# A change to a kernel

A Trainium2 kernel in raw Bass. Each change is traced through the code before it is run; then its result is given, and at the end why.

## The inputs

From the reference program:

~~~python
D_MODEL = 1024
BATCH = 1
SEQ = 512
DEPTH = 2
N_MEM = 256
DN_HEADS = 4
DN_DK = 128
DN_DV = 128
DN_CONV = 4
DN_CHUNK = 64
SWA_HEADS = 8
SWA_KV_HEADS = 2
SWA_DH = 64
WINDOW = 128
XA_HEADS = 4
XA_DH = 128
D_FF = 2816
N_BRANCH = 3
BRANCH_W = 512
DEEPNORM_ALPHA = (2 * DEPTH) ** 0.25
DEEPNORM_BETA = (8 * DEPTH) ** -0.25
LN_EPS = 1e-5
RMS_EPS = 1e-6
NEG_INF = -1e30
IN_SPLITS = (DN_HEADS * DN_DK, DN_HEADS * DN_DK, DN_HEADS * DN_DV, DN_HEADS, DN_HEADS,
             DN_HEADS * DN_DV, SWA_HEADS * SWA_DH, SWA_KV_HEADS * SWA_DH, SWA_KV_HEADS * SWA_DH,
             XA_HEADS * XA_DH, N_BRANCH * D_MODEL)
D_IN = sum(IN_SPLITS)
VALUE_SEGMENTS = (2, 8)
DEPTH_2 = 1
HEAD_DIM = 64
N_SB = 4
N_MOBA = 4
N_FOX = 4
N_DSA = 4
BRANCH_W_2 = 4 * HEAD_DIM
N_BRANCH_2 = 4
Q_BLOCK = 128
MOBA_BLOCK = 256
MOBA_TOPK = 3
MOBA_Q_CHUNK = 32
DSA_TOPK = 256
IDX_HEADS = 8
IDX_DIM = 32
T5_BUCKETS = 32
T5_MAX_DIST = 128
CONV_W = 3
NEG_BIG = -1e30
P_IN = int(sum(IN_SIZES))
def setup_inputs(seed=0):
    out = dict(first_inputs(seed))
    for name, value in second_inputs(seed + 1).items():
        if name != "x":
            out[name + "_2"] = value
    return out
def setup_inputs(seed=0):
    import zlib
    import numpy as np
    out = dict(_drawn_inputs(seed))
    spreads = {}
    factors = {'mem': 5.15,
     'mem_ln_g': 8.0,
     'mem_ln_b': 8.0,
     'dn_norm_w': 8.0,
     'swa_sinks': 8.0,
     'w_mem_kv': 4.245,
     'norm_mix_g_2': 3.235,
     'norm_ffn_g_2': 3.954,
     'norm_final_g_2': 2.852,
     'fox_b_f_2': 7.109,
     'conv_b_2': 7.645}
    for name, (base, spread) in spreads.items():
        noise = np.random.default_rng([zlib.crc32(name.encode()), seed]).standard_normal(out[name].shape)
        drawn = base * np.exp(spread * noise) if base else spread * noise
        out[name] = __import__('jax').numpy.asarray(drawn.astype(out[name].dtype))
    for name, factor in factors.items():
        out[name] = (out[name] * factor).astype(out[name].dtype)
    return out
~~~

## The kernel

This version passes the check below. Parts that the changes do not touch are left out, as marked.

~~~python
import math
from contextlib import ExitStack
import numpy as np
import concourse.bass as bass
from concourse import mybir
F32 = mybir.dt.float32
F32R = mybir.dt.float32r
ALU = mybir.AluOpType
ACT = mybir.ActivationFunctionType
AX = mybir.AxisListType
P = 128
SEQ = 512
NT = SEQ // P
# ... lines 14 to 38 left out
def const_tables():
# ... lines 40 to 54 left out
    for b in (8, 16, 32, 64):
        t[f"low{b}"] = ((c // b % 2 == 1) & (p // b == c // b - 1)).astype(np.float32)
# ... lines 57 to 69 left out
def layout(entries):
    at, out = 0, {}
    for name, n in entries:
        out[name] = (at, n)
        at += n
    return out, at
# ... lines 76 to 87 left out
        self.lane = lane
    def will(self, tensor="", scalar="", vector=""):
        lane = self.lane
        for k, (sem, names) in enumerate(((lane.tensor, tensor), (lane.scalar, scalar), (lane.vector, vector))):
            for name in names.split():
                lane.raised[k] += 1
                self[name] = (sem, lane.raised[k])
        return self
# ... lines 96 to 100 left out
    def tile(self, i):
        return self.f[:, i * P:(i + 1) * P]
# ... lines 103 to 113 left out
        self.hi, self.lo, self.ready, self.pages = [], [], [], []
# ... lines 115 to 117 left out
        h, l, self.ready[i] = part
# ... lines 119 to 121 left out
        h, l, ready = part
# ... lines 123 to 131 left out
class Later:
    def __init__(self, gen):
        self.gen, self.value, self.done, self.ready, self.needs, self.behind = gen, None, False, 0.0, None, None
# ... lines 135 to 139 left out
    def able(self):
        return self.needs is None or self.needs.done
class Flag:
    done = False
def vec(width, n=1):
    return (("V", 0.06 + width / 760),) * n
def act(width, n=1):
    return (("S", 0.2 + width / 1200),) * n
def mat(width, n=1):
    return 0.0017 * width * n
BLOCK_LOAD = (("V", 0.17), ("S", 0.15))
class Pace:
# ... lines 152 to 161 left out
        w.ready, w.behind = self.when(w), None
# ... lines 163 to 218 left out
    def weave(self, gens):
        works = [Later(g) for g in gens]
        while works:
            w = self.next_of(works, self.now + LAG_US) or self.from_queue(self.now + LAG_US)
            if w is None:
# ... lines 224 to 228 left out
def v4(ap):
    return ap.rearrange("p (i c) -> p i c", i=4)
# ... lines 231 to 236 left out
class Memory:
    def __init__(self, nc, ctx, w, x_t, mem_t, consts, params, table, buckets, out):
# ... lines 239 to 259 left out
        self.bank_aps = [ctx.enter_context(nc.psum_tensor(f"bank{i}", [P, 512], F32)) for i in range(8)]
        self.scratch = nc.dram_tensor("bias_rows", (8, P, 640), F32, kind="Internal").ap()
# ... lines 262 to 276 left out
class Order:
    def idle(self, *a, **k):
        pass
    set_constants = load_constants = constants_ready = load_slab = round_slab = rest_slab = idle
    block_matmuls = split_pair = load_x = first_split = first_scale = add_up = norm_scale = norm_rest = norm_keep = idle
    tiles_sum = mean_matmul = centre = square = square_of_sum = ln_exp = preload_ln = idle
    squares_add = mean_of_two = running_sum = fourfold_mean = shift = mean_square = variance = idle
    last_scale = rms_scale = rms_rest = ffn_act = project_out = project_turn = project_kept = idle
    gate_tanh = gate_times = merge_add = merge_part = idle
    turn_weights = copy_weights = values = softmax_max = softmax_exp = softmax_scale = idle
    load_memory = memory_out = memory_turn = memory_kept = idle
    cross_scores = cross_max = cross_exp = cross_scale = window_scores = idle
# ... lines 289 to 295 stand in the diff
    key_scores = key_mask = key_best = key_penalty = fox_logits = fox_negate = fox_sums = fox_row = fox_bias = idle
    conv_taps = gelu_times = write_out = idle
    early_part = early_mean = early_columns = early_fix = early_roots = idle
    def __init__(self, memory):
        self.m = memory
        self.lanes = {k: Lane(memory.lane_sems[k]) for k in LANES}
        self.banks = Stock([Slot(b) for b in memory.bank_aps])
        self.pages = Stock([Slot(f, r) for f, r in memory.page_aps])
        self.bg = Pace()
        self.order = []
        self.freed, self.multiplied = {}, 0
# ... lines 307 to 329 left out
    def product(self, mat, mt, X, n=512, gain=None):
# ... lines 331 to 356 left out
    def split(self, lane, src, *after, n=512):
        h, l = self.pages.take(), self.pages.take()
        k = self.marks(lane).will(scalar="hi", vector="lo")
        self.split_pair(k, src, h, l, after, n)
# ... lines 361 to 381 left out
    def normalised(self, X, tiles, centred, r, r_ready, g, bcol, keep=None, n=512, paced=False, early=None):
        ks = []
        def tail(m):
# ... lines 385 to 388 left out
            if keep is not None:
# ... lines 390 to 414 left out
    def inverse_root(self, k, o, src, eps, scale, after):
        k.will(scalar="ln root")
        self.ln_exp(k, o, src, eps, scale, after)
# ... lines 418 to 421 left out
        k.will(vector="s1 s2 s3 s4 s5 s6 s7")
# ... lines 423 to 426 left out
        k.will(tensor="mean")
# ... lines 428 to 460 left out
        yield from self.normalised(X, self.R, centred, r, r_ready, g, b, keep=kept, paced=True, early=stats.early)
# ... lines 462 to 464 left out
        after = Squares(self, summed=False)
# ... lines 466 to 504 left out
        before = None
# ... lines 506 to 520 left out
    def ffn(self, source, X, up, down, scale, early, after, scaled=None):
# ... lines 522 to 557 left out
    def project(self, mat, mt, X, n=512, product=None):
# ... lines 559 to 564 left out
    def project_n(self, mat, mt, X, width=P, tiles=NT, product=None):
        q, ready = yield from self.project(mat, mt, X, tiles * P, product)
# ... lines 567 to 571 left out
        k.will(scalar="kept")
# ... lines 573 to 576 left out
    def weights_and_values(self, k, rows, L, vs, outs, i, last):
        nk = L // P
        turned = []
        for a, (ap, page, ready) in enumerate(rows):
# ... lines 581 to 594 left out
    def softmax_rows(self, k, rows, L):
        xs = []
        for a, (p, ready, sink) in enumerate(rows):
            xs.append(self.small(5))
            k.will(vector=f"max{a} " + (f"top{a} " if sink is not None else "") + f"neg{a}")
            self.softmax_max(k, a, p, ready, sink, xs[a], L)
        yield 0, (vec(L) + vec(1, 2)) * len(rows), True
        for a, (p, _, sink) in enumerate(rows):
            k.will(scalar=f"exp{a}" + (f" sink{a}" if sink is not None else ""))
            self.softmax_exp(k, a, p, sink, xs[a], L)
        yield 0, (act(L) + act(1)) * len(rows), True
        for a, (p, _, sink) in enumerate(rows):
            k.will(vector=(f"add{a} " if sink is not None else "") + f"recip{a} scaled{a}")
# ... lines 608 to 610 left out
    def prepare_memory(self):
# ... lines 612 to 626 left out
        for l in range(DEPTH):
            for kv, store in ((0, self.mem_k), (4, self.mem_v)):
                store[l] = []
                for h2 in range(2):
                    p = self.pages.take()
                    for a in range(2):
# ... lines 633 to 644 left out
                        k.will(tensor="turned")
                        self.memory_turn(k, q, b)
                        self.pages.give(q, k["turned"])
# ... lines 648 to 654 left out
    def cross_head(self, l, h, q, O):
# ... lines 656 to 662 left out
        for i in range(NT):
# ... lines 664 to 684 left out
    def window_pair(self, l, j, q, kk, v, O):
# ... lines 686 to 689 left out
        for n in range(NT):
# ... lines 691 to 711 left out
        k.will(vector="r0 r1 r2 r3")
# ... lines 713 to 715 left out
        k.will(tensor="rows")
# ... lines 717 to 721 left out
        k.will(scalar="abs exp")
        self.softplus_abs(k, v, work, after)
        yield 0, act(16, 2), True
        k.will(scalar="log", vector="softplus")
# ... lines 726 to 736 left out
        D.will(scalar="be ea", vector="g0 g1 g2 g3")
# ... lines 738 to 741 left out
        D.will(vector="hbe1 be1 nea e0 e1 e2 e3")
# ... lines 743 to 745 left out
        D.will(tensor="sums", scalar="gc eg", vector="ngc beg")
# ... lines 747 to 790 left out
    def head(self, h, D, c, qkv, outs):
        take, give = self.pages.take, self.pages.give
        bank, release = self.banks.take, self.banks.give
# ... lines 794 to 798 left out
        d1, d2, e_ = take(), take(), take()
        k.will(vector="d1 d2 gl", scalar="e a0 b0 t0 a1 b1 t1 a2 b2 t2 a3 b3 t3 egl")
        self.head_decay(k, h, D, c, rows, d1, d2, e_, gl, ktl, egl)
        release(rows, k["e"])
        yield mat(P, 4), vec(SEQ, 2) + vec(4) + act(SEQ) + act(P, 12), False
        b = bank()
        kbe, tke, vb = take(), take(), take()
        k.will(tensor="kturn", vector="kbe tke")
        self.head_turn_keys(k, h, D, c, b, kp, kbe, tke, ktl)
        release(b, k["tke"])
        b = bank()
        k.will(tensor="vturn", vector="vb")
        self.head_turn_values(k, h, D, c, b, vv, vb)
        release(b, k["vb"])
        give(vv, k["vturn"])
        yield 0.9, vec(SEQ, 3), False
        b = bank()
        k.will(tensor="kk", vector="kkd A")
        self.head_keys_keys(k, h, D, c, b, kp, d1)
        release(b, k["kkd"])
        b = bank()
        k.will(tensor="kq", vector="Q qd")
        self.head_keys_queries(k, b, kp, q, d2, e_)
        release(b, k["Q"])
        give(kp, k["kq"])
        give(e_, k["qd"])
# ... lines 825 to 835 stand in the diff
            old = [k["n1"], k["n1t"]]
            k.will(tensor="s1" + (" s2" if lev == 0 else ""), vector="n1t" if lev == 0 else "", scalar="n1")
            self.base_square(k, old, b1, b2, n1, n1t)
            if lev == 0:
# ... lines 840 to 877 stand in the diff
        b = bank()
        k.will(tensor="w", scalar="wt")
        self.head_w(k, b, kbe, xt, wt)
        release(b, k["wt"])
        give(kbe, k["w"])
        yield mat(P, 4), act(SEQ), True
        S, vn, out = take(), take(), bank()
        for i in range(NT):
            b = bank()
            k.will(tensor="new", scalar="vn")
            self.chain_new(k, i, b, xt, vb, wt, S, vn)
            release(b, k["vn"])
            yield mat(P, 2 if i else 1), act(P), True
            k.will(tensor="out")
            self.chain_out(k, i, out, S, q, vn, d2)
            if i < NT - 1:
                b = bank()
                old = k.get("S")
                k.will(tensor="state", vector="S")
                self.chain_state(k, i, old, b, tke, vn, S, egl)
                release(b, k["S"])
                yield mat(P, 3 if i else 2), vec(P), True
        for z in (S, vn, xt, wt, vb, tke, d2, q):
            give(z, k["out"], k["S"])
        o = take()
        k.will(scalar="o")
        self.head_out(k, out, o)
        release(out, k["o"])
# ... lines 906 to 916 left out
        o, ready = outs[h]
# ... lines 918 to 923 left out
        k.will(tensor="sum", scalar="ln")
        self.finish_sum(k, b, q)
        self.banks.give(b, k["ln"])
        k.will(scalar="root")
# ... lines 928 to 930 left out
        k.will(vector="scale times")
# ... lines 932 to 939 left out
    def bias_rows(self):
# ... lines 941 to 944 left out
        for h in range(8):
# ... lines 946 to 949 left out
            b, b2 = self.banks.take(), self.banks.take()
            p, p2 = self.pages.take(), self.pages.take()
            k.will(tensor="rows", scalar="wide narrow")
            self.bias_matmul(k, h, th, o0, o1, b, b2, p, p2)
            self.pages.give(th, k["rows"])
            self.banks.give(b, k["wide"])
            self.banks.give(b2, k["narrow"])
# ... lines 957 to 969 left out
    def stick_breaking(self, jt, q, kk, v, O):
# ... lines 971 to 975 left out
        for a in range(2):
            rows = slice(64 * a, 64 * a + 64)
            zs, ss = [], []
            for i in range(NT):
# ... lines 980 to 991 left out
            for i in range(NT):
# ... lines 993 to 996 left out
            for i in range(NT):
# ... lines 998 to 1003 left out
                yield mat(W * (NT - i + 1) // 2), vec(W) + act(W) + vec(P), i == NT - 1
            k.will(tensor="values")
            self.stick_values(k, a, rows, out, vals, zs)
            for i in range(NT):
# ... lines 1008 to 1015 left out
    def causal_softmax(self, jt, q, kk, vof, bias, O):
# ... lines 1017 to 1021 left out
        for i in range(NT):
            L = (i + 1) * P
            rows = []
            for a in range(2):
# ... lines 1026 to 1031 left out
                if own is not None:
# ... lines 1033 to 1043 left out
    def best_keys(self, ixq, ixk, nar, nar_ready, pen):
# ... lines 1045 to 1047 left out
        for i in range(1, NT):
# ... lines 1049 to 1179 left out
        self.bg.straight(mg.add(1, joined(OS), final=True))
# ... lines 1181 to 1312 left out
        self.bg.straight(mg.add(3, joined(ODS), final=True))
# ... lines 1314 to 1358 left out
        self.eps_ln, self.eps_rms, self.eps_q, self.one, self.eps_4 = (cb[:, i:i + 1] for i in range(5))
# ... lines 1360 to 1372 left out
    def tile(self, m):
        o = self.o
        q = o.pages.take()
        k = o.marks("norm").will(scalar="square")
        o.square(k, q, o.R[m].f[:, :], o.Rt[m], 512)
        self.sq.append((m, q, k["square"]))
        if self.early:
            self.early.tile(m)
        if m == 6:
            o.preload_ln()
# ... lines 1383 to 1421 left out
class Spread(Squares):
# ... lines 1423 to 1425 left out
        self.one, self.shifts = None, []
# ... lines 1427 to 1431 left out
        before = k.get("s")
        k.will(vector="s")
        o.running_sum(k, self.one, m, self.s, before)
        self.one = -1
    def tile(self, m):
        self.add(m)
        if m > 1:
            super().tile(m)
# ... lines 1440 to 1444 left out
    def between(self, m):
        if self.shifts:
            n, at = self.shifts.pop(0)
# ... lines 1448 to 1472 left out
        k.will(tensor="left", scalar="square", vector="variance")
# ... lines 1474 to 1490 left out
class Early:
    def __init__(self, o, number):
        self.o, self.number, self.X, self.count = o, number, Operand(DT), 2
        self.begun, self.fixed, self.end, self.bank = 0, 0, None, None
# ... lines 1495 to 1497 left out
    def tile(self, m):
        o = self.o
        h, l = o.pages.take(), o.pages.take()
        k = o.marks("early").will(scalar="round", vector="rest")
        o.early_part(k, m, self.gain(m), h, l)
        self.X.put(m, (h, l, k["rest"]))
        o.Rt[m] = k["rest"]
# ... lines 1505 to 1513 left out
    def product(self, mat, mt):
        o, at = self.o, self.begun
# ... lines 1516 to 1530 left out
        if self.number is not None:
            part, cols = o.pages.take(), o.small(2)
            k.will(vector="rounded columns", scalar="part")
            o.early_columns(k, self.all_full, self.bank, cols, self.mean, self.k["mean"], part, at)
        k.will(vector="times" if part is None else "times plus")
        o.early_fix(k, b, self.r, self.r_ready, part)
        end = b.full = k["times" if part is None else "plus"]
        if part is not None:
# ... lines 1539 to 1541 left out
        if self.fixed == self.count and self.number is not None:
            o.banks.give(self.bank, end)
# ... lines 1544 to 1553 left out
class EarlyTwice(Early):
# ... lines 1555 to 1565 left out
        self.k.will(vector="roots means")
# ... lines 1567 to 1569 left out
    def product(self, mat, mt):
        o, at = self.o, self.begun
        self.begun += 1
        if self.bank is None:
            self.bank = o.banks.take()
        b = yield from o.product(mat, mt, self.X, gain=(self.bank, self.number, at))
        if at == self.count - 1:
# ... lines 1577 to 1583 left out
        k.will(vector="rounded columns", scalar="part")
        o.early_columns(k, self.all_full, self.bank, cols, self.mean, self.k["means"], part, at, False)
        k.will(vector="times plus bias")
# ... lines 1587 to 1591 left out
        if self.fixed == self.count:
            o.banks.give(self.bank, end)
# ... lines 1594 to 1616 left out
    def add(self, n, O, final=False):
# ... lines 1618 to 1642 left out
        p, ready = self.M[m]
# ... lines 1644 to 1655 left out
    def wait_ge(self, sem, value):
        if self.passed.get(sem.num, 0) < value:
            self.passed[sem.num] = value
            self.e.wait_ge(sem, value)
    def clear(self, slot):
        for sem, value in slot.free:
            self.wait_ge(sem, value)
class Tensor(Engine):
    def four(self, b, f):
        for i in range(NT):
            x, y = f(i)
            last = self.e.matmul(b.tile(i), x, y, start=True, stop=True)
        return last
    def turn(self, b, ap, tiles):
        for i in range(tiles):
            last = self.e.transpose(b.tile(i), ap[:, i * P:(i + 1) * P], self.const("ident"))
        return last
    def constants_ready(self):
        self.wait_ge(self.m.s_cst, 16 * CONST_PARTS)
    def block_matmuls(self, b, s, j, X, kt, n, first, final, signals, gain):
# ... lines 1676 to 1682 left out
        if gain:
            bank, number, at = gain
            two = self.m.gains[:, number * 8 + kt::NGAIN]
            self.clear(bank)
            self.wait_ge(*self.setup["gain_rest"])
            self.e.matmul(bank.f[:, 4 * at:4 * at + 4], hi, two, start=first, stop=False)
            self.e.matmul(bank.f[:, 4 * at:4 * at + 4], lo, two, start=False, stop=final)
# ... lines 1690 to 1692 left out
    def mean_matmul(self, k, b, src, start, stop, after):
# ... lines 1694 to 1696 left out
        self.e.matmul(b.cols(src.shape[1]), self.const("mean"), src, start=start, stop=stop).then_inc(k.lane.tensor, 1)
# ... lines 1698 to 1704 left out
    def project_turn(self, k, q, ready, b, tiles):
        self.clear(b)
        self.wait_ge(*ready)
        self.turn(b, q.f, tiles).then_inc(k.lane.tensor, 1)
    def turn_weights(self, k, a, b, ap, nk, ready):
        self.clear(b)
        self.wait_ge(*ready)
        self.turn(b, ap, nk).then_inc(k.lane.tensor, 1)
# ... lines 1713 to 1715 left out
        for kb, (v, ready, rows) in enumerate(parts):
# ... lines 1717 to 1720 left out
    def memory_turn(self, k, q, b):
        self.clear(b)
        self.wait_ge(*k["out"])
        self.turn(b, q.f, 2).then_inc(k.lane.tensor, 1)
# ... lines 1725 to 1736 left out
    def row_matmul(self, k, b, s, prefix):
        self.clear(b)
        for i in range(NT):
# ... lines 1740 to 1753 left out
    def head_turn_keys(self, k, h, D, c, b, kp, kbe, tke, ktl):
        self.clear(b)
        self.wait_ge(*k["k"])
        self.turn(b, kp.f, NT).then_inc(k.lane.tensor, 1)
    def head_turn_values(self, k, h, D, c, b, vv, vb):
        self.clear(b)
        self.wait_ge(*k["v"])
        self.turn(b, vv.f, NT).then_inc(k.lane.tensor, 1)
    def head_keys_keys(self, k, h, D, c, b, kp, d1):
        self.clear(b)
        self.four(b, lambda i: (kp.tile(i), kp.tile(i))).then_inc(k.lane.tensor, 1)
    def head_keys_queries(self, k, b, kp, q, d2, e_):
# ... lines 1766 to 1772 stand in the diff
    def base_square(self, k, old, b1, b2, n1, n1t):
        self.clear(b1)
        for mark in old:
            self.wait_ge(*mark)
        self.four(b1, lambda i: (n1t.tile(i), n1.tile(i))).then_inc(k.lane.tensor, 1)
# ... lines 1778 to 1803 stand in the diff
        self.wait_ge(*k["xt"])
        self.four(b, lambda i: (kbe.tile(i), xt.tile(i))).then_inc(k.lane.tensor, 1)
    def chain_new(self, k, i, b, xt, vb, wt, S, vn):
        self.clear(b)
        self.wait_ge(*k["xt"])
        self.wait_ge(*k["vb"])
        last = self.e.matmul(b.cols(P), xt.tile(i), vb.tile(i), start=True, stop=i == 0)
        if i:
            self.wait_ge(*k["wt"])
            self.wait_ge(*k["S"])
            last = self.e.matmul(b.cols(P), wt.tile(i), S.cols(P), start=False, stop=True)
        last.then_inc(k.lane.tensor, 1)
    def chain_out(self, k, i, out, S, q, vn, d2):
# ... lines 1817 to 1824 left out
    def chain_state(self, k, i, old, b, tke, vn, S, egl):
        self.clear(b)
        self.wait_ge(*k["tke"])
        self.e.matmul(b.cols(P), tke.tile(i), vn.tile(i), start=True, stop=True).then_inc(k.lane.tensor, 1)
# ... lines 1829 to 1832 left out
    def bias_matmul(self, k, h, th, o0, o1, b, b2, p, p2):
        self.clear(b)
        self.clear(b2)
# ... lines 1836 to 1838 left out
        self.e.matmul(b2.cols(P), th.f[0:33, 0:P], o1.f[0:33, 0:P], start=True, stop=True).then_inc(k.lane.tensor, 1)
# ... lines 1840 to 1845 left out
    def stick_sums(self, k, i, b, zs, ss):
        W = SEQ - i * P
        self.clear(b)
        self.wait_ge(*k[f"part{NT - 1}"])
        last = self.e.matmul(b.cols(W), self.const("ntri"), ss[i].cols(W), start=True, stop=i == NT - 1)
        for j in range(i + 1, NT):
            last = self.e.matmul(b.f[:, (j - i) * P:W], self.const("nones"), ss[j].cols(SEQ - j * P), start=False,
                                 stop=j == NT - 1)
        last.then_inc(k.lane.tensor, 1)
    def stick_values(self, k, a, rows, out, vals, zs):
        self.clear(out)
        self.wait_ge(*k["vals"])
        for i in range(NT):
            self.wait_ge(*k[f"weight{i}"])
            last = self.e.matmul(out.f[rows, i * P:SEQ], vals.f[:, i * P + 64 * a:i * P + 64 * a + 64],
                                 zs[i].cols(SEQ - i * P), start=i == 0, stop=i == NT - 1)
# ... lines 1862 to 1876 left out
    def fox_sums(self, k, b, fl, cc):
        self.clear(b)
        self.wait_ge(*k["softplus"])
        for i in range(NT):
# ... lines 1881 to 1885 left out
class Scalar(Engine):
# ... lines 1887 to 1898 left out
    def constants_ready(self):
# ... lines 1900 to 1903 left out
        self.e.activation(halves(gains)[:, :, 0:NGAIN - 8], halves(own)[:, :, 0:NGAIN - 8], ACT.Copy)
        self.wait_ge(*self.setup["both"])
        self.e.activation(halves(gains)[:, :, NGAIN - 8:NGAIN], halves(self.both), ACT.Copy) \
            .then_inc(self.setup.lane.scalar, 1)
        self.wait_ge(*self.setup["alb"])
    def round_slab(self, s):
# ... lines 1910 to 1912 left out
        self.e.activation(self.m.w_hi[:, s % NHI, :], self.m.raw[:, s % NRAW, :], ACT.Copy) \
            .then_inc(self.m.s_hi, 1)
    def split_pair(self, k, src, h, l, after, n):
# ... lines 1916 to 1918 left out
        self.e.activation(h.r[:, 0:n], src, ACT.Copy).then_inc(k.lane.scalar, 1)
    def first_split(self, k, m, h, l):
        self.clear(h)
        self.wait_ge(self.m.s_x[m], 16)
        self.e.activation(h.r[:, :], self.R[m].f[:, :], ACT.Copy).then_inc(k.lane.scalar, 1)
    def first_scale(self, k, m):
        x = self.R[m].f[:, :]
        self.wait_ge(*self.Rt[m])
        self.e.activation(x, x, ACT.Copy, scale=ALPHA).then_inc(k.lane.scalar, 1)
# ... lines 1928 to 1934 left out
    def square(self, k, q, src, ready, n):
        self.clear(q)
        self.wait_ge(*ready)
        self.e.activation(q.cols(n), src, ACT.Square).then_inc(k.lane.scalar, 1)
    def ln_exp(self, k, o, src, eps, scale, after):
        o_ = o.cols(src.shape[1])
# ... lines 1941 to 1944 left out
        self.e.activation(o_, src, ACT.Ln, bias=eps, scale=scale).then_inc(k.lane.scalar, 1)
# ... lines 1946 to 1950 left out
    def fourfold_mean(self, k, b, c):
        self.clear(c)
        self.wait_ge(*k["mean"])
        self.e.activation(c.f[:, :], b.f[:, :], ACT.Copy, scale=4.0).then_inc(k.lane.scalar, 1)
# ... lines 1955 to 1962 left out
    def rms_scale(self, k, m, p, h, g, r, r_ready):
        self.clear(h)
        self.wait_ge(*k["scale"])
        self.e.activation(h.r[:, :], p.f[:, :], ACT.Copy).then_inc(k.lane.scalar, 1)
    def ffn_act(self, k, gate, lift, s, h, l):
# ... lines 1968 to 1973 left out
        self.e.activation(h.r[:, :], s.f[:, :], ACT.Copy).then_inc(k.lane.scalar, 1)
    def early_part(self, k, m, g, h, l):
        self.clear(h)
        self.wait_ge(*self.Rt[m])
        self.e.activation(h.r[:, :], self.R[m].f[:, :], ACT.Copy, scale=g).then_inc(k.lane.scalar, 1)
    def early_columns(self, k, full, bank, cols, mean, mean_ready, part, at=0, biased=True):
# ... lines 1980 to 1985 left out
        else:
            self.e.activation(part.f[:, :], mean.f[:, :], ACT.Copy, scale=cols[:, 0:1]).then_inc(k.lane.scalar, 1)
    def project_out(self, k, b, p, n):
        self.clear(p)
        self.wait_ge(*b.full)
        self.e.activation(p.cols(n), b.cols(n), ACT.Copy).then_inc(k.lane.scalar, 1)
    def project_kept(self, k, b, p, width, tiles):
        src = b.cols(tiles * P).rearrange("p (i c) -> p i c", i=tiles)[:, :, 0:width]
        dst = p.cols(tiles * width).rearrange("p (i c) -> p i c", i=tiles)
        self.clear(p)
        self.wait_ge(*k["turned"])
        self.e.activation(dst, src, ACT.Copy).then_inc(k.lane.scalar, 1)
# ... lines 1998 to 2002 left out
    def merge_part(self, k, p, ready, h, l):
        self.clear(h)
        self.wait_ge(*ready)
        self.e.activation(h.r[:, :], p.f[:, :], ACT.Copy, scale=0.5).then_inc(k.lane.scalar, 1)
    def copy_weights(self, k, a, b, q, L):
        self.clear(q)
        self.wait_ge(*k[f"turn{a}"])
        self.e.activation(q.cols(L), b.cols(L), ACT.Copy).then_inc(k.lane.scalar, 1)
    def softmax_exp(self, k, a, p, sink, x, L):
# ... lines 2012 to 2014 left out
        if sink is not None:
            self.table(ACT.Exp)
            self.e.activation(x[:, 4:5], sink, ACT.Exp, bias=x[:, 1:2]).then_inc(k.lane.scalar, 1)
    def memory_out(self, k, b, p, at):
        self.clear(p)
        self.wait_ge(*b.full)
        self.e.activation(p.f[:, at:at + NMEM], b.cols(NMEM), ACT.Copy).then_inc(k.lane.scalar, 1)
    def memory_kept(self, k, b, p, at):
        self.clear(p)
        self.wait_ge(*k["turned"])
        self.e.activation(p.f[:, at:at + NMEM], b.cols(NMEM), ACT.Copy).then_inc(k.lane.scalar, 1)
# ... lines 2026 to 2037 left out
    def softplus_ln(self, k, v, work):
        self.table(ACT.Ln)
        self.wait_ge(*k["exp"])
        self.e.activation(work, work, ACT.Ln, bias=self.one).then_inc(k.lane.scalar, 1)
    def conv(self, k, l, m, b, p, z):
        self.clear(p)
        self.wait_ge(*b.full)
        self.e.activation(p.f[:, :], b.f[:, :], ACT.Copy, scale=self.col("conv", (l * 4 + 3) * 12 + m)) \
# ... lines 2046 to 2059 left out
    def decay_sums(self, D, b, g, gc, eg, ngc, be, beg):
        self.wait_ge(*D["sums"])
        self.e.activation(gc, b.cols(16), ACT.Copy).then_inc(D.lane.scalar, 1)
# ... lines 2063 to 2076 left out
    def head_decay(self, k, h, D, c, rows, d1, d2, e_, gl, ktl, egl):
# ... lines 2078 to 2081 left out
        self.e.activation(e_.f[:, :], rows.f[:, :], ACT.Exp).then_inc(k.lane.scalar, 1)
        self.wait_ge(*D["gc"])
        self.wait_ge(*D["ngc"])
        for i in range(NT):
            j = 4 * i + h
            gc, ngc = c["gc"][:, j:j + 1], c["ngc"][:, j:j + 1]
            self.table(ACT.Exp)
            self.e.activation(d1.tile(i), d1.tile(i), ACT.Exp, bias=gc).then_inc(k.lane.scalar, 1)
            self.table(ACT.Exp)
            self.e.activation(d2.tile(i), d2.tile(i), ACT.Exp, bias=ngc).then_inc(k.lane.scalar, 1)
            self.table(ACT.Exp)
# ... lines 2093 to 2110 stand in the diff
        self.e.activation(wt.f[:, :], b.f[:, :], ACT.Copy, scale=-1.0).then_inc(k.lane.scalar, 1)
    def chain_new(self, k, i, b, xt, vb, wt, S, vn):
        self.clear(vn)
        self.wait_ge(*k["new"])
        self.e.activation(vn.tile(i), b.cols(P), ACT.Copy).then_inc(k.lane.scalar, 1)
    def head_out(self, k, out, o):
        self.clear(o)
        self.wait_ge(*k["out"])
        self.e.activation(o.f[:, :], out.f[:, :], ACT.Copy).then_inc(k.lane.scalar, 1)
    def finish_square(self, k, o, q):
        self.clear(q)
# ... lines 2122 to 2136 left out
    def bias_matmul(self, k, h, th, o0, o1, b, b2, p, p2):
        self.clear(p)
        self.wait_ge(*k["rows"])
        self.e.activation(p.f[:, :], b.f[:, :], ACT.Copy).then_inc(k.lane.scalar, 1)
        self.clear(p2)
        self.e.activation(p2.cols(P), b2.cols(P), ACT.Copy).then_inc(k.lane.scalar, 1)
# ... lines 2143 to 2150 left out
    def stick_ln(self, k, ss):
        for i, s in enumerate(ss):
# ... lines 2153 to 2155 left out
            self.e.activation(s.cols(W), s.cols(W), ACT.Ln, bias=self.one).then_inc(k.lane.scalar, 1)
# ... lines 2157 to 2165 left out
    def fox_sums(self, k, b, fl, cc):
        self.wait_ge(*k["sums"])
        self.e.activation(cc, b.cols(16), ACT.Copy, scale=-1.0).then_inc(k.lane.scalar, 1)
    def fox_row(self, k, b, p):
        self.clear(p)
        self.wait_ge(*b.full)
        self.e.activation(p.f[:, :], b.f[:, :], ACT.Copy).then_inc(k.lane.scalar, 1)
# ... lines 2173 to 2177 left out
    def gelu_times(self, k, first, g, u, h, l):
# ... lines 2179 to 2183 left out
        self.e.activation(h.r[:, :], g.f[:, :], ACT.Copy).then_inc(k.lane.scalar, 1)
class Vector(Engine):
# ... lines 2186 to 2189 left out
    def constants_ready(self):
# ... lines 2191 to 2203 left out
        self.e.tensor_tensor(lo[:, :, 0:NGAIN - 8], halves(own)[:, :, 0:NGAIN - 8], hi[:, :, 0:NGAIN - 8].bitcast(F32),
                             ALU.subtract)
        self.e.tensor_tensor(lo[:, :, NGAIN - 8:NGAIN], halves(self.both), hi[:, :, NGAIN - 8:NGAIN].bitcast(F32),
                             ALU.subtract).then_inc(self.setup.lane.vector, 1)
    def rest_slab(self, s):
        self.wait_ge(self.m.s_hi, s + 1)
        self.e.tensor_tensor(self.m.w_lo[:, s % NRAW, :], self.m.raw[:, s % NRAW, :],
                             self.m.w_hi[:, s % NHI, :].bitcast(F32), ALU.subtract).then_inc(self.m.s_lo, 1)
    def split_pair(self, k, src, h, l, after, n):
        self.clear(l)
        self.wait_ge(*k["hi"])
        self.e.tensor_tensor(l.r[:, 0:n], src, h.r[:, 0:n].bitcast(F32), ALU.subtract).then_inc(k.lane.vector, 1)
    def first_split(self, k, m, h, l):
        self.clear(l)
        self.wait_ge(*k["hi"])
        self.e.tensor_tensor(l.r[:, :], self.R[m].f[:, :], h.r[:, :].bitcast(F32), ALU.subtract) \
# ... lines 2220 to 2232 left out
    def norm_rest(self, k, tile, bcol, h, l, n):
        self.clear(l)
        self.wait_ge(*k["round"])
        self.e.scalar_tensor_tensor(out=l.r[:, 0:n], in0=tile.cols(n), scalar=bcol, in1=h.r[:, 0:n].bitcast(F32),
                                    op0=ALU.add, op1=ALU.subtract).then_inc(k.lane.vector, 1)
# ... lines 2238 to 2246 left out
    def centre(self, k, tile, b, mean, ready, n):
        self.wait_ge(*mean)
        self.wait_ge(*ready)
        self.e.tensor_tensor(tile.cols(n), tile.cols(n), b.cols(n), ALU.subtract).then_inc(k.lane.vector, 1)
# ... lines 2251 to 2254 left out
    def running_sum(self, k, one, m, s, before):
        x = self.R[m].f[:, :]
        if before is None:
# ... lines 2258 to 2261 left out
        if one >= 0:
            self.wait_ge(*self.Rt[one])
            self.e.tensor_tensor(s.f[:, :], self.R[one].f[:, :], x, ALU.add).then_inc(k.lane.vector, 1)
        else:
            self.e.tensor_tensor(s.f[:, :], s.f[:, :], x, ALU.add).then_inc(k.lane.vector, 1)
    def shift(self, k, t, c, double):
# ... lines 2268 to 2270 left out
        self.e.tensor_tensor(x, x, c.f[:, :], ALU.subtract).then_inc(k.lane.vector, 1)
    def early_part(self, k, m, g, h, l):
        self.clear(l)
        self.wait_ge(*k["round"])
        self.e.scalar_tensor_tensor(out=l.r[:, :], in0=self.R[m].f[:, :], scalar=g, in1=h.r[:, :].bitcast(F32),
                                    op0=ALU.mult, op1=ALU.subtract).then_inc(k.lane.vector, 1)
# ... lines 2277 to 2282 left out
    def early_columns(self, k, full, bank, cols, mean, mean_ready, part, at=0, biased=True):
        a = 4 * at
        self.wait_ge(*full)
        self.e.tensor_scalar(cols, bank.f[:, a:a + 2], 1.0, None, ALU.mult).then_inc(k.lane.vector, 1)
        self.wait_ge(*k["rounded"])
        self.e.tensor_tensor(cols, cols, bank.f[:, a + 2:a + 4], ALU.add).then_inc(k.lane.vector, 1)
# ... lines 2289 to 2294 left out
    def early_fix(self, k, b, r, r_ready, part, second=None, cols=None):
# ... lines 2296 to 2298 left out
        if part is not None:
# ... lines 2300 to 2302 left out
        if second is not None:
# ... lines 2304 to 2306 left out
    def variance(self, k, v, r):
        self.wait_ge(*k["var"])
        self.wait_ge(*k["square"])
        self.e.tensor_tensor(r.f[:, :], v.f[:, :], r.f[:, :], ALU.subtract).then_inc(k.lane.vector, 1)
# ... lines 2311 to 2322 left out
    def rms_rest(self, k, p, h, l):
        self.clear(l)
        self.wait_ge(*k["round"])
        self.e.tensor_tensor(l.r[:, :], p.f[:, :], h.r[:, :].bitcast(F32), ALU.subtract).then_inc(k.lane.vector, 1)
    def ffn_act(self, k, gate, lift, s, h, l):
# ... lines 2328 to 2332 left out
        self.e.tensor_tensor(l.r[:, :], s.f[:, :], h.r[:, :].bitcast(F32), ALU.subtract).then_inc(k.lane.vector, 1)
# ... lines 2334 to 2342 left out
    def merge_part(self, k, p, ready, h, l):
        self.clear(l)
        self.wait_ge(*k["round"])
        self.e.scalar_tensor_tensor(out=l.r[:, :], in0=p.f[:, :], scalar=0.5, in1=h.r[:, :].bitcast(F32),
                                    op0=ALU.mult, op1=ALU.subtract).then_inc(k.lane.vector, 1)
    def softmax_max(self, k, a, p, ready, sink, x, L):
# ... lines 2349 to 2351 left out
        if sink is not None:
# ... lines 2353 to 2355 left out
    def softmax_scale(self, k, a, p, sink, x, L):
        if sink is None:
# ... lines 2358 to 2381 left out
    def row_columns(self, k, s, gcols, g_ready, idx):
        self.clear(s)
        self.wait_ge(*g_ready)
        for i in range(NT):
# ... lines 2386 to 2431 left out
    def head_decay(self, k, h, D, c, rows, d1, d2, e_, gl, ktl, egl):
        g4 = v4(rows.f[:, :])
        self.clear(d1)
        self.wait_ge(*rows.full)
        self.e.tensor_tensor(v4(d1.f[:, :]), bc(self.const("before")), g4, ALU.subtract).then_inc(k.lane.vector, 1)
        self.clear(d2)
        self.e.tensor_tensor(v4(d2.f[:, :]), g4, bc(self.const("since")), ALU.add).then_inc(k.lane.vector, 1)
        self.e.tensor_copy(gl, g4[:, :, P - 1:P]).then_inc(k.lane.vector, 1)
    def head_turn_keys(self, k, h, D, c, b, kp, kbe, tke, ktl):
        g4 = v4(b.f[:, :])
# ... lines 2442 to 2444 left out
        self.e.tensor_tensor(v4(kbe.f[:, :]), g4, percol(c["beg"], h), ALU.mult).then_inc(k.lane.vector, 1)
        self.clear(tke)
        self.wait_ge(*k["t3"])
        self.e.tensor_tensor(v4(tke.f[:, :]), g4,
                             ktl.rearrange("p (i o) -> p i o", o=1).broadcast_to([P, 4, P]), ALU.mult) \
            .then_inc(k.lane.vector, 1)
    def head_turn_values(self, k, h, D, c, b, vv, vb):
# ... lines 2452 to 2454 left out
        self.e.tensor_tensor(v4(vb.f[:, :]), v4(b.f[:, :]), percol(c["hbe"], h), ALU.mult).then_inc(k.lane.vector, 1)
    def head_keys_keys(self, k, h, D, c, b, kp, d1):
        self.wait_ge(*k["kk"])
        self.wait_ge(*k["a3"])
        self.e.tensor_tensor(d1.f[:, :], d1.f[:, :], b.f[:, :], ALU.mult).then_inc(k.lane.vector, 1)
        self.wait_ge(*k["kkd"])
        self.wait_ge(*D["be1"])
        self.e.tensor_tensor(v4(d1.f[:, :]), v4(d1.f[:, :]), percol(c["be"], h), ALU.mult) \
            .then_inc(k.lane.vector, 1)
    def head_keys_queries(self, k, b, kp, q, d2, e_):
        self.wait_ge(*k["kq"])
        self.wait_ge(*k["b3"])
# ... lines 2467 to 2473 stand in the diff
        self.e.tensor_tensor(v4(n1.f[:, :]), v4(d1.f[:, :]), n8, ALU.mult).then_inc(k.lane.vector, 1)
# ... lines 2475 to 2483 stand in the diff
    def base_square(self, k, old, b1, b2, n1, n1t):
        if b2 is not None:
# ... lines 2486 to 2511 stand in the diff
            self.clear(S)
            self.e.tensor_copy(S.cols(P), b.cols(P)).then_inc(k.lane.vector, 1)
        else:
            self.wait_ge(*k["egl"])
            self.wait_ge(*old)
            self.wait_ge(*k["out"])
            self.e.scalar_tensor_tensor(out=S.cols(P), in0=S.cols(P), scalar=egl[:, i:i + 1], in1=b.cols(P),
                                        op0=ALU.mult, op1=ALU.add).then_inc(k.lane.vector, 1)
    def finish_scale(self, k, l, o, q):
        self.wait_ge(*k["root"])
        self.e.scalar_tensor_tensor(out=o.f[:, :], in0=o.f[:, :], scalar=self.col("dn_norm", l), in1=q.f[:, :],
# ... lines 2523 to 2544 left out
    def stick_logs(self, k, i, z, s):
# ... lines 2546 to 2550 left out
        self.e.tensor_tensor(z.cols(W), z.cols(W), s.cols(W), ALU.subtract).then_inc(k.lane.vector, 1)
# ... lines 2552 to 2594 left out
    def fox_logits(self, k, fl, nar, nar_ready):
# ... lines 2596 to 2598 left out
        for i in range(NT):
# ... lines 2600 to 2617 left out
    def gelu_times(self, k, first, g, u, h, l):
# ... lines 2619 to 2623 left out
        self.e.tensor_tensor(l.r[:, :], g.f[:, :], h.r[:, :].bitcast(F32), ALU.subtract).then_inc(k.lane.vector, 1)
# ... lines 2625 to 2630 left out
class Sync(Engine):
# ... lines 2632 to 2657 left out
    def load_bias_tile(self, h, p):
        src = bass.AP(tensor=self.m.scratch.tensor, offset=h * 640 * P + 127, ap=[[639, P], [1, 512]])
        self.clear(p)
        self.wait_ge(self.m.s_rows[h], 32)
        self.e.dma_start(p.f[:, :], src).then_inc(self.m.s_tile[h], 16)
# ... lines 2663 to 2722 left out
def over_rows(a):
    return np.broadcast_to(a.reshape(1, -1), (P, a.size))
# ... lines 2725 to 2739 left out
    for n, (mat, mt, kt) in enumerate(order):
# ... lines 2741 to 2760 left out
~~~

## The check

Each version is built for the chip and then run in the instruction-level simulator with its race detector on. The run must end, and the outputs must be finite and agree with the reference within bounds. A version can fail by a data race, a semaphore race, a deadlock, NaN or inf, wrong values, a read of memory that it has not written, or a refusal by the build. The simulator fills memory that was never written with NaN and refuses most reads of bytes that still belong to an earlier tile.

## Change 1, to the kernel above

~~~diff
--- before.py
+++ after.py
@@ -289,7 +289,7 @@
     row_columns = row_matmul = softplus_abs = softplus_ln = conv = double_silu = idle
     decay_inputs = decay_scale = decay_sums = unit_square = unit_sum = unit_root = unit_scale = idle
     head_decay = head_turn_keys = head_turn_values = head_keys_keys = head_keys_queries = head_base = base_square = base_multiply = idle
-    level_mask = level_product = level_update = head_w = chain_new = chain_out = chain_state = head_out = idle
+    inverse_turn = level_mask = level_product = level_update = last_update = head_w = chain_new = chain_out = chain_state = head_out = idle
     finish_square = finish_sum = finish_root = finish_scale = finish_gate = output_gate = idle
     bias_start = bias_column = bias_matmul = bias_store = load_bias_tile = idle
     stick_scores = stick_ln = stick_logs = stick_sums = stick_values = soft_scores = idle
@@ -825,11 +825,11 @@
         yield mat(P, 8), vec(SEQ, 3), True
         b = bank()
         at, n1, n1t, x, xt = take(), take(), take(), take(), take()
-        k.will(tensor="Aturn", scalar="AT", vector="n1 n1t x xt")
-        self.head_base(k, b, d1, at, n1, n1t, x, xt)
+        k.will(tensor="Aturn", scalar="AT", vector="n1 n1t xt")
+        self.head_base(k, b, d1, at, n1, n1t, xt)
         release(b, k["AT"])
         give(d1, k["n1"], k["AT"])
-        yield 0.45, vec(SEQ) + act(SEQ) + vec(SEQ, 4), True
+        yield 0.45, vec(SEQ) + act(SEQ) + vec(SEQ, 2), True
         for lev in range(2):
             b1 = bank()
             b2 = bank() if lev == 0 else None
@@ -840,38 +840,44 @@
                 release(b2, k["n1t"])
             release(b1, k["n1"])
             yield mat(P, 8 if lev == 0 else 4), vec(SEQ) if lev == 0 else act(SEQ), True
-            b1, b2 = bank(), bank()
-            k.will(tensor="m1 m2")
-            self.base_multiply(k, b1, b2, n1, x, xt)
-            k.will(vector="x xt")
-            release(b1, k["x"])
-            release(b2, k["xt"])
+            b = bank()
+            k.will(tensor="m", vector="xt")
+            self.base_multiply(k, b, n1, xt)
+            release(b, k["xt"])
             if lev == 0:
-                yield mat(P, 8), vec(SEQ, 2), True
+                yield mat(P, 4), vec(SEQ), True
         low, prod = n1, n1t
-        k["used"] = k["m2"]
+        k["used"] = k["m"]
         k.will(vector="low")
-        self.level_mask(k, "low8", low, at, k["m2"])
-        yield mat(P, 8), vec(SEQ, 3), True
+        self.level_mask(k, "low8", low, at, k["m"])
+        yield mat(P, 4), vec(SEQ), True
+        def turned(src, dst, name, ready):
+            b = bank()
+            k.will(tensor="turned", scalar=name)
+            self.inverse_turn(k, b, src, ready, dst)
+            release(b, k[name])
+        turned(xt, x, "x", k["xt"])
+        yield 0.45, act(SEQ), True
         for size in (8, 16, 32, 64):
-            b1 = bank()
+            b = bank()
             k.will(tensor="p", scalar="prod")
-            self.level_product(k, b1, low, x, prod)
-            release(b1, k["prod"])
+            self.level_product(k, b, low, x, prod)
+            release(b, k["prod"])
+            if size > 8:
+                turned(x, xt, "xt", k["x"])
             if size < 64:
                 k.will(vector="low")
                 self.level_mask(k, f"low{2 * size}", low, at, k["p"])
-            yield mat(P, 4), act(SEQ), True
-            b2 = bank()
-            b1 = bank() if size < 64 else None
-            k.will(tensor="u2" + (" u1" if size < 64 else ""))
-            self.level_update(k, b1, b2, prod, x, xt)
-            k.will(vector="x xt" if size < 64 else "xt")
+            yield mat(P, 4) + (0.45 if size > 8 else 0), act(SEQ, 2 if size > 8 else 1), True
+            b = bank()
+            k.will(tensor="u", vector="x" if size < 64 else "xt")
             if size < 64:
-                release(b1, k["x"])
-            release(b2, k["xt"])
-            k["used"] = k["u1" if size < 64 else "u2"]
-            yield mat(P, 8 if size < 64 else 4), vec(SEQ, 3 if size < 64 else 1), True
+                self.level_update(k, b, prod, x, xt)
+            else:
+                self.last_update(k, b, prod, xt)
+            release(b, k["x" if size < 64 else "xt"])
+            k["used"] = k["u"]
+            yield mat(P, 4), vec(SEQ, 2 if size < 64 else 1), True
         for z in (n1t, at, x):
             give(z, k["used"])
         wt = n1
@@ -1766,7 +1772,7 @@
         self.clear(b)
         self.wait_ge(*k["q"])
         self.four(b, lambda i: (kp.tile(i), q.tile(i))).then_inc(k.lane.tensor, 1)
-    def head_base(self, k, b, d1, at, n1, n1t, x, xt):
+    def head_base(self, k, b, d1, at, n1, n1t, xt):
         self.clear(b)
         self.wait_ge(*k["A"])
         self.turn(b, d1.f, NT).then_inc(k.lane.tensor, 1)
@@ -1778,26 +1784,30 @@
         if b2 is not None:
             self.clear(b2)
             self.four(b2, lambda i: (n1.tile(i), n1t.tile(i))).then_inc(k.lane.tensor, 1)
-    def base_multiply(self, k, b1, b2, n1, x, xt):
-        self.clear(b1)
+    def base_multiply(self, k, b, n1, xt):
+        self.clear(b)
         self.wait_ge(*k["n1"])
         self.wait_ge(*k["xt"])
-        self.four(b1, lambda i: (xt.tile(i), n1.tile(i))).then_inc(k.lane.tensor, 1)
-        self.clear(b2)
-        self.four(b2, lambda i: (n1.tile(i), xt.tile(i))).then_inc(k.lane.tensor, 1)
-    def level_product(self, k, b1, low, x, prod):
-        self.clear(b1)
+        self.four(b, lambda i: (n1.tile(i), xt.tile(i))).then_inc(k.lane.tensor, 1)
+    def inverse_turn(self, k, b, src, ready, dst):
+        self.clear(b)
+        self.wait_ge(*ready)
+        self.turn(b, src.f, NT).then_inc(k.lane.tensor, 1)
+    def level_product(self, k, b, low, x, prod):
+        self.clear(b)
         self.wait_ge(*k["low"])
         self.wait_ge(*k["x"])
-        self.four(b1, lambda i: (low.tile(i), x.tile(i))).then_inc(k.lane.tensor, 1)
-    def level_update(self, k, b1, b2, prod, x, xt):
-        self.clear(b2)
+        self.four(b, lambda i: (low.tile(i), x.tile(i))).then_inc(k.lane.tensor, 1)
+    def level_update(self, k, b, prod, x, xt):
+        self.clear(b)
         self.wait_ge(*k["prod"])
         self.wait_ge(*k["xt"])
-        self.four(b2, lambda i: (prod.tile(i), xt.tile(i))).then_inc(k.lane.tensor, 1)
-        if b1 is not None:
-            self.clear(b1)
-            self.four(b1, lambda i: (xt.tile(i), prod.tile(i))).then_inc(k.lane.tensor, 1)
+        self.four(b, lambda i: (xt.tile(i), prod.tile(i))).then_inc(k.lane.tensor, 1)
+    def last_update(self, k, b, prod, xt):
+        self.clear(b)
+        self.wait_ge(*k["prod"])
+        self.wait_ge(*k["xt"])
+        self.four(b, lambda i: (prod.tile(i), xt.tile(i))).then_inc(k.lane.tensor, 1)
     def head_w(self, k, b, kbe, xt, wt):
         self.clear(b)
         self.wait_ge(*k["kbe"])
@@ -2093,18 +2103,21 @@
             self.e.activation(ktl[:, i:i + 1], gl[:, i:i + 1], ACT.Exp, bias=ngc).then_inc(k.lane.scalar, 1)
         self.table(ACT.Exp)
         self.e.activation(egl, gl, ACT.Exp).then_inc(k.lane.scalar, 1)
-    def head_base(self, k, b, d1, at, n1, n1t, x, xt):
+    def head_base(self, k, b, d1, at, n1, n1t, xt):
         self.clear(at)
         self.wait_ge(*k["Aturn"])
         self.e.activation(at.f[:, :], b.f[:, :], ACT.Copy).then_inc(k.lane.scalar, 1)
     def base_square(self, k, old, b1, b2, n1, n1t):
         self.wait_ge(*k["s1" if b2 is None else "s2"])
-        self.wait_ge(*k["x"])
         self.e.activation(n1.f[:, :], b1.f[:, :], ACT.Copy).then_inc(k.lane.scalar, 1)
-    def level_product(self, k, b1, low, x, prod):
+    def inverse_turn(self, k, b, src, ready, dst):
+        self.clear(dst)
+        self.wait_ge(*k["turned"])
+        self.e.activation(dst.f[:, :], b.f[:, :], ACT.Copy).then_inc(k.lane.scalar, 1)
+    def level_product(self, k, b, low, x, prod):
         self.wait_ge(*k["p"])
         self.wait_ge(*k["used"])
-        self.e.activation(prod.f[:, :], b1.f[:, :], ACT.Copy).then_inc(k.lane.scalar, 1)
+        self.e.activation(prod.f[:, :], b.f[:, :], ACT.Copy).then_inc(k.lane.scalar, 1)
     def head_w(self, k, b, kbe, xt, wt):
         self.wait_ge(*k["w"])
         self.wait_ge(*k["used"])
@@ -2467,7 +2480,7 @@
         self.e.tensor_tensor(d2.f[:, :], d2.f[:, :], b.f[:, :], ALU.mult).then_inc(k.lane.vector, 1)
         self.wait_ge(*k["e"])
         self.e.tensor_tensor(q.f[:, :], q.f[:, :], e_.f[:, :], ALU.mult).then_inc(k.lane.vector, 1)
-    def head_base(self, k, b, d1, at, n1, n1t, x, xt):
+    def head_base(self, k, b, d1, at, n1, n1t, xt):
         n8, one = bc(self.const("nblock8")), bc(self.const("ident"))
         self.clear(n1)
         self.wait_ge(*k["A"])
@@ -2475,9 +2488,6 @@
         self.clear(n1t)
         self.wait_ge(*k["AT"])
         self.e.tensor_tensor(v4(n1t.f[:, :]), v4(at.f[:, :]), n8, ALU.mult).then_inc(k.lane.vector, 1)
-        self.clear(x)
-        self.wait_ge(*k["n1"])
-        self.e.tensor_tensor(v4(x.f[:, :]), v4(n1.f[:, :]), one, ALU.add).then_inc(k.lane.vector, 1)
         self.clear(xt)
         self.wait_ge(*k["n1t"])
         self.e.tensor_tensor(v4(xt.f[:, :]), v4(n1t.f[:, :]), one, ALU.add).then_inc(k.lane.vector, 1)
@@ -2486,26 +2496,20 @@
             self.wait_ge(*k["s2"])
             self.wait_ge(*k["xt"])
             self.e.tensor_copy(n1t.f[:, :], b2.f[:, :]).then_inc(k.lane.vector, 1)
-    def base_multiply(self, k, b1, b2, n1, x, xt):
-        self.wait_ge(*k["m1"])
-        self.wait_ge(*k["x"])
-        self.e.tensor_tensor(x.f[:, :], x.f[:, :], b1.f[:, :], ALU.add).then_inc(k.lane.vector, 1)
-        self.wait_ge(*k["m2"])
-        self.wait_ge(*k["xt"])
-        self.e.tensor_tensor(xt.f[:, :], xt.f[:, :], b2.f[:, :], ALU.add).then_inc(k.lane.vector, 1)
+    def base_multiply(self, k, b, n1, xt):
+        self.wait_ge(*k["m"])
+        self.e.tensor_tensor(xt.f[:, :], xt.f[:, :], b.f[:, :], ALU.add).then_inc(k.lane.vector, 1)
     def level_mask(self, k, name, low, at, after):
         self.wait_ge(*after)
         self.wait_ge(*k["AT"])
         self.e.tensor_tensor(v4(low.f[:, :]), v4(at.f[:, :]), bc(self.const(name)), ALU.mult) \
             .then_inc(k.lane.vector, 1)
-    def level_update(self, k, b1, b2, prod, x, xt):
-        if b1 is not None:
-            self.wait_ge(*k["u1"])
-            self.wait_ge(*k["x"])
-            self.e.tensor_tensor(x.f[:, :], x.f[:, :], b1.f[:, :], ALU.subtract).then_inc(k.lane.vector, 1)
-        self.wait_ge(*k["u2"])
-        self.wait_ge(*k["xt"])
-        self.e.tensor_tensor(xt.f[:, :], xt.f[:, :], b2.f[:, :], ALU.subtract).then_inc(k.lane.vector, 1)
+    def level_update(self, k, b, prod, x, xt):
+        self.wait_ge(*k["u"])
+        self.e.tensor_tensor(x.f[:, :], x.f[:, :], b.f[:, :], ALU.subtract).then_inc(k.lane.vector, 1)
+    def last_update(self, k, b, prod, xt):
+        self.wait_ge(*k["u"])
+        self.e.tensor_tensor(xt.f[:, :], xt.f[:, :], b.f[:, :], ALU.subtract).then_inc(k.lane.vector, 1)
     def chain_state(self, k, i, old, b, tke, vn, S, egl):
         self.wait_ge(*k["state"])
         if i == 0:
~~~

### Trace

1. The hunks in diff order:
   - Stub list: adds `inverse_turn` and `last_update` to the idle methods.
   - `head`, base: drops the `x` mark and the vector write of page `x`. The vector marks become `n1 n1t xt`.
   - `head`, lev loop: one bank `b` instead of `b1, b2`. The marks `m` (tensor) and `xt` (vector) are now both declared before `base_multiply`.
   - `head`, after the loop: `turned` transposes `xt` into `x` through one bank, with marks `turned` and `x` (now on the scalar semaphore).
   - `head`, levels: one product bank. For size > 8 there is a turn of `x` into `xt`. One update bank takes marks `u` and `x`, or `u` and `xt` at size 64.
   - Tensor: `base_multiply` and `level_update` shrink to one product each. `inverse_turn` and `last_update` are new.
   - Scalar: `base_square` loses its wait on `x`, and `inverse_turn` copies a bank to a page.
   - Vector: the write of `x` in `head_base` goes. The adds and subtracts are single, without waits on `x` or `xt`.

2. How a mark gets its value. `will` runs `lane.raised[k] += 1` and then `self[name] = (sem, lane.raised[k])`. A later `will` of the same name therefore replaces the stored pair. Code that needs the earlier value saves it first: `old = [k["n1"], k["n1t"]]` stands before the `will` for `base_square`, and `old = k.get("S")` before `k.will(... vector="S")`. The removed code reached the same end another way: it called `self.base_multiply(...)` before `k.will(vector="x xt")`.

3. `head_base`, with the vector count of this lane called V at entry. `n1` = V+1, `n1t` = V+2, `xt` = V+3. Vector emits three instructions, each with one increment. The `xt` add waits on `n1t` and reads `n1t` and the constant. Its former neighbour, `x = n1 + one`, is gone. `give(d1, k["n1"], k["AT"])` still covers d1's vector and tensor readers, because `AT` follows the `Aturn` transpose. This part closes.

4. `base_square`, lev 0. `old` holds the earlier `n1` and `n1t`. The new `n1t` = V+4 and the new `n1` is a scalar count. Does dropping Scalar's wait on `x` expose a read of `n1`? The only vector reader of `n1` was the removed `x` add. The tensor readers are both products ahead of `s2`, and Scalar waits on `s2` at lev 0. At lev 1 it waits on `s1`, which follows the earlier `m` product in tensor order; the Trainium skill states that matmuls start and complete in program order. Vector's `n1t` copy keeps its waits on `s2` and `xt`. This closes.

5. `base_multiply`, lev 0. `k.will(tensor="m", vector="xt")` runs first, so `k["xt"]` becomes V+5 and `k["m"]` becomes, say, T. Then Tensor executes:
   - `self.clear(b)`
   - `self.wait_ge(*k["n1"])`, the scalar copy, which is satisfiable
   - `self.wait_ge(*k["xt"])`, which now asks for V+5
   - the four matmuls, with the increment to T on the last.

   Vector executes `self.wait_ge(*k["m"])`, asking for T, and then the add whose `then_inc` makes V+5.

   Can Tensor's wait be met in any other way? Up to this point Vector's increments on the semaphore reach V+4 (steps 3 and 4). The V+5 increment is the add itself, and it sits behind the wait for T. If other works share the lane, `will` numbers their increments in the same running count, so those declared earlier lie below this one. Those declared later sit behind the blocked instruction on the in-order vector queue.

6. Could the cached `passed` value suppress the wait? `if self.passed.get(sem.num, 0) < value` skips it only where Tensor has already waited for at least V+5 on that semaphore. V+5 was created by this very `will`, so no earlier wait could name it. The wait is emitted.

   Could the call be evaluated late, after some other value is stored? A later value of `xt` would be V+5 or higher, or the later scalar mark, which `turned` creates for work further down the queue. That does not help either. Tensor waits for Vector, Vector waits for Tensor, and the cycle does not depend on the schedule.

7. The turn after the loop. `turned(xt, x, "x", k["xt"])` evaluates `k["xt"]` as an argument, and `k.will(tensor="turned", scalar=name)` follows inside, so the wait is for the vector add already declared. Scalar clears `x` and waits on `turned`. The first write of page `x` is therefore this copy, and `level_product` waits on `k["x"]` before reading it. This is sound on its own.

8. Levels. At size 16, `turned(x, xt, "xt", k["x"])` captures the vector value of `x` from size 8. Does Scalar overwrite `xt` while Tensor reads it? The last reader is the update product at size 8, ahead of this transpose on Tensor, and Scalar waits on `turned`. Does Vector change `x` while Tensor transposes it? Vector waits on `u`, which comes after the transpose. `level_update` waits on `k["xt"]`, while its preceding `will` renamed only `x`, so that wait names the old value and is satisfiable for sizes 8, 16 and 32. At size 8 this is the vector `xt` of lev 1.

   The algebra holds too. With `x` = X and `xt` its transpose, `four(xt, prod)` yields X·prod for `x`, and the last step's `(prod, xt)` yields the transpose of that update.

9. Size 64. `k.will(tensor="u", vector="xt")` runs before `last_update`. Tensor's `last_update` has `self.wait_ge(*k["xt"])`, now the value that Vector raises only after `self.wait_ge(*k["u"])`. Here `turned` had just declared `xt` on the scalar semaphore, and this `will` hides that pair. It is a second cycle of the same form as step 5, met later.

10. `level_mask` rewrites `low` after `k["m"]`, or after `k["p"]` in the loop, and each names the last tensor reader of `n1` or `low`. Scalar's `level_product` waits on `used`, which is `m` or `u`, covering the last reader of `prod`. No race shows there.

11. Ranking. The cycle in the first `base_multiply` (T needs V+5, V+5 needs T) comes first and is certain on every schedule. The cycle in `last_update` would follow. The races looked for close on printed waits. The forecast is a stop of the tensor and vector queues in the first head, before any output is compared.

Verdict before the run: it deadlocks (chance of passing: 3 in 100).

### Result

The version deadlocked.

~~~text
DeadlockException: Deadlock detected!
simulate(): machine quiescent with 52 timeline(s) still parked — deadlock:
  core 0 I-21714: parked on SemWait { wait: SyncWait { sync_type: semaphore, id: 175, ant_name: Some("blocks_multiplied"), wait_mode: sem_ge_imm, wait_value: Some(245), wait_reg: None }, receive_overhead_ns: 8 }
  core 0 I-27899: parked on SemWait { wait: SyncWait { sync_type: semaphore, id: 124, ant_name: Some("head0_tensor"), wait_mode: sem_ge_imm, wait_value: Some(9), wait_reg: None }, receive_overhead_ns: 7 }
[cut]
~~~

## Trying a fix

Steps 5 and 9 found it. The wait for `head0_tensor` at 9 is likely step 5's wait on `m`; the `blocks_multiplied` wait at 245 is likely downstream, and the list is cut. Both products need the old `xt`, so the vector mark must follow each call.

~~~diff
--- before.py
+++ after.py
@@ -842,6 +842,7 @@
             yield mat(P, 8 if lev == 0 else 4), vec(SEQ) if lev == 0 else act(SEQ), True
             b = bank()
-            k.will(tensor="m", vector="xt")
+            k.will(tensor="m")
             self.base_multiply(k, b, n1, xt)
+            k.will(vector="xt")
             release(b, k["xt"])
             if lev == 0:
@@ -871,9 +872,10 @@
             yield mat(P, 4) + (0.45 if size > 8 else 0), act(SEQ, 2 if size > 8 else 1), True
             b = bank()
-            k.will(tensor="u", vector="x" if size < 64 else "xt")
+            k.will(tensor="u")
             if size < 64:
                 self.level_update(k, b, prod, x, xt)
             else:
                 self.last_update(k, b, prod, xt)
+            k.will(vector="x" if size < 64 else "xt")
             release(b, k["x" if size < 64 else "xt"])
             k["used"] = k["u"]
~~~

Tensor now waits for the `xt` that already exists: the vector value in `base_multiply`, the scalar copy in `last_update`. Vector waits on `m` or `u`, which orders its write after both. Each mark is still declared before `release`, and the counts are unchanged. `head_w` still finds the final vector `xt`. The remaining risk is a race or a bank shortage that the deadlock hid, in the new turns or in lines left out; the printed waits show none. Chance of passing: 90 in 100.

The patched version passed the check.

The run confirms that the patched version ends and passes in the simulator; it was not run on a chip. The patch cures the fault, adds no order and gives up no part of the change. The `last_update` part was not run alone. Moving the mark `x` for sizes 8 to 32 was not needed, since `level_update` does not wait on `x`. Tying the count 9 to `m` guesses at one mark in left-out lines.

## Why change 1 failed

The deciding rule comes from the code: a wait must look up a mark's value before `will` replaces it, unless the new value can be raised without that wait. Before the change the order of lines protected both places, since each `k.will(vector=...)` stood after `base_multiply` or `level_update`. A chip would hang too: the hang page of the Trainium skill lists unsatisfiable semaphore waits as a cause.

The trace in hindsight. The forecast was right, and by the real cause. Step 5 decided it, with step 2's reading of `will`; the counts V+1 to V+5 come out the same when recounted. Step 9's second cycle is real in the code, though the run stopped earlier and did not show it; the patched version removes it too. The simulator pass supports the closures in steps 4, 7, 8 and 10 for the simulator only. Step 5's remark on shared lanes touched left-out lines but reasoned from `will` and the in-order queue.

To carry over. Where marks are looked up by name when an instruction is emitted, check in any change that merges or moves a `will` whether the call after it still waits on a name just redeclared. If so, follow whether the new value can be raised before that wait is passed.
